# A change to a kernel

A Trainium2 kernel in Tile for eight cores. Each change is traced through the code before it is run; then its result is given, and at the end why.

## The inputs

From the reference program:

~~~python
D_MODEL = 1024
BATCH = 1
SEQ = 1024
DEPTH = 1
HEAD_DIM = 64
N_HEADS_A = 8
N_KV_A = 2
GQA_GROUP = N_HEADS_A // N_KV_A
N_HEADS_B = 8
WIDTH_A = N_HEADS_A * HEAD_DIM
WIDTH_B = N_HEADS_B * HEAD_DIM
KV_WIDTH_A = N_KV_A * HEAD_DIM
IN_WIDTH = WIDTH_A + 2 * KV_WIDTH_A + 3 * WIDTH_B
D_FF = 2816
CONV_WIDTH = 3
GRID_W = 64
ROPE_THETA = 10000.0
ROPE_AXIS_DIM = HEAD_DIM // 2
Q_BLOCK = 128
DIL_BLOCK = 64
DILATED_PATTERNS = ((128, 1), (512, 4), (2048, 16))
NORM_EPS = 1e-6
NEG_INF = -1e30
kernel_name = "hybrid_gqa_axialrope_dilated_alibi_convffn"
_drawn_inputs = setup_float32
def setup_float32(seed: int = 0) -> dict:
    key = jax.random.key(0)
    ks = jax.random.split(key, 16)
    f32 = jnp.float32
    def gain(k, n):
        return 1.0 + 0.05 * jax.random.normal(k, (n,), f32)
    return {
        "x": jax.random.normal(ks[0], (BATCH, SEQ, D_MODEL), f32),
        "norm1_g": gain(ks[1], D_MODEL),
        "w_in": jax.random.normal(ks[2], (D_MODEL, IN_WIDTH), f32) * D_MODEL ** -0.5,
        "qa_norm_g": gain(ks[3], HEAD_DIM),
        "ka_norm_g": gain(ks[4], HEAD_DIM),
        "qb_norm_g": gain(ks[5], HEAD_DIM),
        "kb_norm_g": gain(ks[6], HEAD_DIM),
        "outa_norm_g": gain(ks[7], WIDTH_A),
        "outb_norm_g": gain(ks[8], WIDTH_B),
        "w_out": jax.random.normal(ks[9], (WIDTH_A + WIDTH_B, D_MODEL), f32) * (WIDTH_A + WIDTH_B) ** -0.5,
        "norm2_g": gain(ks[10], D_MODEL),
        "w_up": jax.random.normal(ks[11], (D_MODEL, 2 * D_FF), f32) * D_MODEL ** -0.5,
        "conv_w": jax.random.normal(ks[12], (CONV_WIDTH, 2 * D_FF), f32) * CONV_WIDTH ** -0.5,
        "conv_b": 0.02 * jax.random.normal(ks[13], (2 * D_FF,), f32),
        "w_down": jax.random.normal(ks[14], (D_FF, D_MODEL), f32) * D_FF ** -0.5,
    }
def setup_float32(seed=0):
    import zlib
    import numpy as np
    out = dict(_drawn_inputs(seed))
    spreads = {}
    factors = {'conv_b': 4.717}
    for name, (base, spread) in spreads.items():
        noise = np.random.default_rng([zlib.crc32(name.encode()), seed]).standard_normal(out[name].shape)
        drawn = base * np.exp(spread * noise) if base else spread * noise
        out[name] = __import__('jax').numpy.asarray(drawn.astype(out[name].dtype))
    for name, factor in factors.items():
        out[name] = (out[name] * factor).astype(out[name].dtype)
    return out
def setup_inputs():
    return {k: jnp.asarray(v).astype(jnp.bfloat16) for k, v in setup_float32(0).items()}
~~~

## The kernel

This version passes the check below.

~~~python
import contextlib
import numpy as np
import concourse.bass as bass
from concourse import mybir
BF = mybir.dt.bfloat16
F32 = mybir.dt.float32
I32 = mybir.dt.int32
A = mybir.AluOpType
AF = mybir.ActivationFunctionType
AX = mybir.AxisListType
ET = mybir.EngineType
EPS = 1e-6
NEG = -1e30
LIMIT = 0x41A00000
GRP = [list(range(8))]
def input_shard_spec():
    return {}
def _bf16(a):
    return np.ascontiguousarray(a.astype(mybir.dt.np(BF)))
def _tables():
    rows = 1024 // 64
    row = np.repeat(np.arange(rows, dtype=np.float32), 64)
    col = np.tile(np.arange(64, dtype=np.float32), rows)
    inv = (np.float32(10000.0) ** (-np.arange(0, 32, 2, dtype=np.float32) / 32)).astype(np.float32)
    ar, ac = row[:, None] * inv[None], col[:, None] * inv[None]
    cr, sr, cc, sc = np.cos(ar), np.sin(ar), np.cos(ac), np.sin(ac)
    C = np.concatenate([cr, cr, cc, cc], 1)
    S = np.concatenate([-sr, sr, -sc, sc], 1)
    cs = np.stack([C, S], 1).reshape(8, 128, 2, 64).transpose(1, 2, 0, 3)
    p = np.arange(128)[:, None]
    b = np.zeros((8, 128, 640), np.float64)
    for h in range(8):
        slope = 2.0 ** (-(h + 1))
        d = np.arange(256)[None] - 64 - p
        b[h, :, :256] = np.where(np.abs(d) <= 64, -slope * np.abs(d), NEG)
        for i in range(3):
            d = np.arange(128)[None] + 128 * (1 - i) - p
            m = (np.abs(d) <= 64).astype(np.float64) + (d % 4 == 0)
            b[h, :, 256 + 128 * i : 384 + 128 * i] = np.where(
                m > 0, -slope * 4 * np.abs(d) + np.log(np.maximum(m, 1)), NEG
            )
    return _bf16(cs), _bf16(b), _bf16(np.exp(b)), _bf16(np.eye(128))
def kernel(tc, ins, outs):
    nc = tc.nc
    V, S, G, T = nc.vector, nc.scalar, nc.gpsimd, nc.tensor
    cs_np, bias_np, exp_np, id_np = _tables()
    d_cs = nc.inline_tensor(cs_np, name="rope_tab")
    d_bias = nc.inline_tensor(bias_np, name="bias_tab")
    d_exp = nc.inline_tensor(exp_np, name="expbias_tab")
    d_id = nc.inline_tensor(id_np, name="ident_tab")
    es = contextlib.ExitStack()
    def sbp(st, name, side="left", bufs=1):
        return st.enter_context(tc.sbuf_pool(name=name, bufs=bufs, side=side, reuse_waits="tile"))
    def psp(st, name, side="left", bufs=1):
        return st.enter_context(tc.psum_pool(name=name, bufs=bufs, side=side, reuse_waits="tile"))
    with es:
        cst = sbp(es, "cst")
        wts = sbp(es, "wts")
        ident = cst.tile([128, 128], BF, name="ident")
        vecT = cst.tile([128, 4, 44], F32, name="vecT")
        taps = cst.tile([128, 11, 4, 3, 33], BF, name="taps")
        gT = cst.tile([128, 3, 8], F32, name="gT")
        blk = cst.tile([128, 128], BF, name="blk")
        onesD = cst.tile([128, 128], BF, name="onesD")
        epsc = cst.tile([128, 1], F32, name="epsc")
        send = [cst.tile([128, 8, 66 + 2 * h], BF, name=f"send{h}") for h in range(2)]
        recv = [cst.tile([128, 8, 66 + 2 * h], BF, name=f"recv{h}") for h in range(2)]
        xown = [cst.tile([128, 8, 66 + 2 * h], BF, name=f"xown{h}") for h in range(2)]
        wout = wts.tile([128, 8, 1024], BF, name="wout")
        wup = [wts.tile([128, 8, 2, 256], BF, name=f"wup{i}") for i in range(11)]
        ea = contextlib.ExitStack()
        att = sbp(ea, "att", "right")
        pap = sbp(ea, "pap", "right", 5)
        eb = contextlib.ExitStack()
        p1 = sbp(eb, "p1")
        wk = sbp(eb, "wk", bufs=2)
        vec = att.tile([44, 4, 128], BF, name="vec")
        vg = att.tile([8, 3, 128], BF, name="vg")
        gq = p1.tile([128, 4, 64], BF, name="gq")
        gr = p1.tile([1, 4, 64], BF, name="gr")
        w_sb = p1.tile([128, 8, 6, 64], BF, name="w_sb")
        tab = p1.tile([128, 2, 8, 64], BF, name="tab")
        xT = p1.tile([128, 8, 1056], BF, name="xT")
        ropeC = p1.tile([128, 8, 2, 64], BF, name="ropeC")
        ropeS = p1.tile([128, 8, 2, 64], BF, name="ropeS")
        gsw = p1.tile([128, 2, 64], BF, name="gsw")
        ebt = att.tile([128, 640], BF, name="ebt")
        bias = att.tile([128, 640], BF, name="bias")
        def loadx(t):
            nc.sync.dma_start_transpose(
                out=xT[:, :, 16 + 128 * t : 144 + 128 * t], in_=ins["x"][0, 128 * t : 128 * t + 128, :]
            )
        S.preload_act_table_set("natural_log_exp_and_others")
        pida = nc.scalar.partition_id()
        loadx(0)
        G.dma_start(out=ident[:], in_=d_id[:])
        G.dma_start(out=vg[0:8, 0, :], in_=ins["norm1_g"].rearrange("(j p) -> j p", p=128))
        pid = nc.sync.partition_id()
        pidv = nc.vector.partition_id()
        wi = ins["w_in"]
        wqb = wi[:, 768:2304].rearrange("(k p) (i c) -> p k i c", p=128, i=3)
        wkv = wi[:, 512:768].rearrange("(k p) (i c) -> p k i c", p=128, i=2)
        wqa = wi[:, 0:512].rearrange("(k p) c -> p k c", p=128)
        pidg = nc.gpsimd.partition_id()
        for n in range(12):
            kk, i = n // 6, n % 6
            ks = slice(4 * kk, 4 * kk + 4)
            q, r = (nc.sync, pid) if n in (4, 5, 8, 9) else (G, pidg) if n in (6, 7) else (S, pida)
            if i == 0:
                src = wqa[:, ks, bass.ds(r * 64, 64)]
            elif i % 2:
                src = wqb[:, ks, i // 2, bass.ds(r * 64, 64)]
            else:
                src = wkv[:, ks, i // 2 - 1, bass.ds((r // 4) * 64, 64)]
            q.dma_start(out=w_sb[:, ks, i, :], in_=src)
        for n, g in enumerate(["qa_norm_g", "qb_norm_g", "ka_norm_g", "kb_norm_g"]):
            G.dma_start(out=gr[:, n, :], in_=ins[g][:].rearrange("(o d) -> o d", o=1))
        loadx(1)
        nc.sync.dma_start(out=tab[:], in_=d_cs[:])
        for t in range(2, 8):
            loadx(t)
        nc.sync.dma_start(out=ebt[:], in_=d_exp[bass.ds(pid, 1), :, :].rearrange("o p f -> (o p) f"))
        nc.sync.dma_start(out=bias[:], in_=d_bias[bass.ds(pid, 1), :, :].rearrange("o p f -> (o p) f"))
        wo = ins["w_out"].rearrange("(two r p) n -> two p r n", two=2, p=64)
        for r in range(0, 8, 2):
            for two in range(2):
                nc.sync.dma_start(out=wout[64 * two : 64 * two + 64, r : r + 2, :], in_=wo[two, :, r : r + 2, :])
        wu = ins["w_up"].rearrange("(k p) (g n) -> g p k n", p=128, g=2)
        for i in range(11):
            for g in range(2):
                for k in range(0, 8, 2):
                    nc.sync.dma_start(
                        out=wup[i][:, k : k + 2, g, :], in_=wu[g][:, k : k + 2, 256 * i : 256 * i + 256]
                    )
        ec = contextlib.ExitStack()
        with ea:
            qTA = att.tile([128, 1024], BF, name="qTA")
            kTA = att.tile([128, 1024], BF, name="kTA")
            qTB = att.tile([128, 1024], BF, name="qTB")
            kTB = att.tile([128, 1024], BF, name="kTB")
            vv = att.tile([128, 8, 4, 64], BF, name="vv")
            vB4 = att.tile([128, 8, 128], BF, name="vB4")
            cab = att.tile([128, 2], F32, name="cab")
            cmx = att.tile([128, 1], F32, name="cmx")
            can = att.tile([128, 2], F32, name="can")
            gmx = p1.tile([128, 4], F32, name="gmx")
            gB = p1.tile([128, 64], BF, name="gB")
            gBT = att.tile([128, 1], F32, name="gBT")
            man = lambda *e: tc.manual_schedule(engines=set(e))
            two = psp(es, "two", bufs=2)
            big = psp(ea, "big", "right", 2)
            po = psp(ea, "po", "right", 1)
            def bank():
                return two.tile([128, 512], F32, name="pt", tag="pt")
            def bankb():
                return two.tile([128, 8, 128], BF, name="ptb", tag="pt")
            def pair():
                return big.tile([128, 2, 512], F32, name="ps", tag="ps")
            def small(src, rows, n):
                ps = bankb()
                for s in range(n):
                    T.transpose(ps[:, s, 0:rows], src[0:rows, s, :], ident[0:rows, 0:rows])
                return ps[:, 0:n, 0:rows]
            def warm(n):
                ps = bank()
                for _ in range(n):
                    T.matmul(ps[:, 0:128], ident[:], ident[:], start=True, stop=True)
            kr = kTB[:].rearrange("d (m r) -> d r m", r=4)
            qr = qTB[:].rearrange("d (m r) -> d r m", r=4)
            WIN = [
                [(1, 0, 0), (2, 0, 256), (0, 1, 0), (3, 1, 192), (4, 1, 384)],
                [(5, 0, 0), (6, 0, 256), (7, 1, 0), (4, 1, 192), (3, 1, 384)],
            ]
            mx = att.tile([128, 32], F32, name="mx")
            nm = att.tile([1, 2, 1024], BF, name="nm")
            one = att.tile([1, 128], BF, name="one")
            mxb = att.tile([128, 24], BF, name="mxb")
            rc = att.tile([128, 512], F32, name="rc")
            rcb = rc[:].bitcast(BF).rearrange("p (a b) -> p a b", a=2)
            def span(h, t):
                lo, hi = max(128 * t - 64, 512 * h, 0), min(128 * t + 192, 512 * h + 512)
                return lo, hi, lo - 128 * t + 64
            class Attention:
                def __init__(self, h, slow, o=None):
                    self.h, self.slow, self.o, self.P = h, slow, o or [None, None], {}
                    self.nB = 0
                    self.steps = [("a", 0), ("a", 1), ("a", 2), ("b1", 0), ("b2", 0), ("a", 3)]
                    if h:
                        self.steps = [("b1", 0), ("b2", 0), ("a", 0), ("a", 1), ("a", 2), ("a", 3)]
                def scores(self, n, weigh=True, split=False):
                    kind, i = self.steps[n]
                    h, slow, q0 = self.h, self.slow, 512 * self.h
                    ps = None if split or slow else pair()
                    if slow:
                        return self.slow_scores(n)
                    P = pap.tile([128, 2, 512], BF, name="P", tag="P")
                    self.P[n] = P
                    f = lambda ap: ap.rearrange("p a b -> p (a b)")
                    if kind == "a":
                        for u in range(2):
                            t = 2 * i + u
                            o = bank() if split else ps[:, u, :]
                            T.matmul(o[:], kTA[:, 128 * t : 128 * t + 128], qTA[:, q0 : q0 + 512], start=True, stop=True)
                            if split:
                                S.activation(P[:, u, :], o[:], AF.Exp)
                        if not split:
                            S.activation(P[:], ps[:], AF.Exp)
                    elif kind == "b1":
                        for t, bk, off in WIN[h]:
                            lo, hi, e0 = span(h, t)
                            o = ps[:, bk, off : off + hi - lo]
                            T.matmul(o, kTB[:, 128 * t : 128 * t + 128], qTB[:, lo:hi], start=True, stop=True)
                        S.activation(f(P[:])[:, 0:960], f(ps[:])[:, 0:960], AF.Exp)
                    else:
                        for r in range(4):
                            for a in range(2):
                                o = ps[:, r // 2, 256 * (r % 2) + 128 * a : 256 * (r % 2) + 128 * a + 128]
                                T.matmul(
                                    o, kr[:, r, 128 * a : 128 * a + 128], qr[:, r, 128 * h : 128 * h + 128], start=True, stop=True
                                )
                        S.activation(P[:], ps[:], AF.Exp)
                    if weigh:
                        self.weigh(n)
                def slow_scores(self, n):
                    kind, i = self.steps[n]
                    h, q0 = self.h, 512 * self.h
                    P = self.P[n] = rcb
                    nmr = nm[:, 1].rearrange("o (m r) -> o r m", r=4)
                    def part(o, k, q, m, b=None):
                        T.matmul(o, k, q, start=True, stop=False)
                        if b is not None:
                            T.matmul(o, ident[:], b, start=False, stop=False)
                        T.matmul(o, one[0:1, 0:128], m, start=False, stop=True)
                    pq = pair()
                    for u in range(2):
                        ps = pq[:, u, :]
                        if kind == "a":
                            t = 2 * i + u
                            part(ps[:], kTA[0:64, 128 * t : 128 * t + 128], qTA[0:64, q0 : q0 + 512], nm[:, 0, q0 : q0 + 512])
                            w = 512
                        elif kind == "b1":
                            w = 0
                            for t, bk, off in WIN[h]:
                                if bk == u:
                                    lo, hi, e0 = span(h, t)
                                    w = off + hi - lo
                                    part(
                                        ps[:, off:w], kTB[0:64, 128 * t : 128 * t + 128], qTB[0:64, lo:hi], nm[:, 1, lo:hi],
                                        bias[:, e0 : e0 + hi - lo],
                                    )
                        else:
                            e0 = 256 + 128 * (1 - h)
                            w = 512
                            for r in (2 * u, 2 * u + 1):
                                for a in range(2):
                                    c = 256 * (r % 2) + 128 * a
                                    part(
                                        ps[:, c : c + 128], kr[0:64, r, 128 * a : 128 * a + 128],
                                        qr[0:64, r, 128 * h : 128 * h + 128], nmr[:, r, 128 * h : 128 * h + 128],
                                        bias[:, e0 + 128 * a : e0 + 128 * a + 128],
                                    )
                        S.activation(P[:, u, 0:w], ps[:, 0:w], AF.Exp)
                def weigh(self, n):
                    kind, h = self.steps[n][0], self.h
                    if self.slow or kind == "a":
                        return
                    P = self.P[n]
                    if kind == "b1":
                        V.tensor_tensor(
                            P[:, 0].rearrange("p (a b) -> p a b", a=2),
                            P[:, 0].rearrange("p (a b) -> p a b", a=2),
                            ebt[:, 0:256].unsqueeze(1).to_broadcast([128, 2, 256]),
                            A.mult,
                        )
                        for t, bk, off in WIN[h][2:]:
                            lo, hi, e0 = span(h, t)
                            o = P[:, bk, off : off + hi - lo]
                            V.tensor_tensor(o, o, ebt[:, e0 : e0 + hi - lo], A.mult)
                    else:
                        e0 = 256 + 128 * (1 - h)
                        g = lambda ap: ap.rearrange("p b (r c) -> p (b r) c", r=2)
                        V.tensor_tensor(g(P[:]), g(P[:]), ebt[:, e0 : e0 + 256].unsqueeze(1).to_broadcast([128, 4, 256]), A.mult)
                def to_b(self, out, lhsT, rhs):
                    self.nB += 1
                    T.matmul(out, lhsT, rhs, start=(self.nB == 1), stop=(self.nB == 13), skip_group_check=True)
                def values(self, n):
                    kind, i = self.steps[n]
                    w = 0 if kind == "a" else 1
                    if self.o[w] is None:
                        self.o[w] = po.tile([128, 512], F32, name=f"o{w}", tag=f"o{w}")
                    oA, oB = self.o
                    h, q0, P = self.h, 512 * self.h, self.P.pop(n)
                    f = lambda ap: ap.rearrange("p a d -> p (a d)")
                    if kind == "a":
                        for u in range(2):
                            t = 2 * i + u
                            T.matmul(oA[:], f(vv[:, t, 0:2, :]), P[:, u, :], start=(t == 0), stop=(t == 7))
                    elif kind == "b1":
                        for t, bk, off in WIN[h]:
                            lo, hi, _e = span(h, t)
                            self.to_b(oB[:, lo - q0 : hi - q0], f(vv[:, t, 2:4, :]), P[:, bk, off : off + hi - lo])
                    else:
                        ov = oB[:].rearrange("p (m r) -> p r m", r=4)
                        for r in range(4):
                            for a in range(2):
                                c = 256 * (r % 2) + 128 * a
                                self.to_b(ov[:, r, :], vB4[:, 2 * r + a, :], P[:, r // 2, c : c + 128])
                def all(self):
                    for n in range(6):
                        self.scores(n)
                        self.values(n)
            def maxima():
                V.memset(one[:], 1.0)
                for t in range(8):
                    for u in range(2):
                        ps = bank()
                        T.matmul(
                            ps[:], qTA[0:64, 128 * t : 128 * t + 128], kTA[0:64, 512 * u : 512 * u + 512], start=True, stop=True
                        )
                        V.reduce_max(mx[:, 2 * t + u : 2 * t + u + 1], ps[:], AX.X)
                    pb = bank()
                    lo, hi = max(128 * t - 64, 0), min(128 * t + 192, 1024)
                    e0 = lo - 128 * t + 64
                    n = hi - lo
                    T.matmul(pb[:, 0:n], qTB[0:64, 128 * t : 128 * t + 128], kTB[0:64, lo:hi], start=True, stop=False)
                    T.matmul(pb[:, 0:n], ident[:], bias[:, e0 : e0 + n], start=False, stop=True)
                    V.reduce_max(mx[:, 16 + t : 17 + t], pb[:, 0:n], AX.X)
                    pb = bank()
                    r, a = t // 2, t % 2
                    for b in range(2):
                        i = 1 - (b - a)
                        o = pb[:, 128 * b : 128 * b + 128]
                        T.matmul(
                            o, qr[0:64, r, 128 * a : 128 * a + 128], kr[0:64, r, 128 * b : 128 * b + 128], start=True, stop=False
                        )
                        T.matmul(o, ident[:], bias[:, 256 + 128 * i : 384 + 128 * i], start=False, stop=True)
                    V.reduce_max(mx[:, 24 + t : 25 + t], pb[:, 0:256], AX.X)
                m2 = mx[:, 0:16].rearrange("p (t u) -> p t u", u=2)
                V.tensor_tensor(mxb[:, 0:8], m2[:, :, 0], m2[:, :, 1], A.max)
                V.tensor_copy(mxb[:, 8:24], mx[:, 16:32])
                for i in range(3):
                    for u in range(2):
                        row = bank()[0:1, :]
                        for t in range(4):
                            k = 8 * i + 4 * u + t
                            T.matmul(row[:, 128 * t : 128 * t + 128], mxb[:, k : k + 1], ident[:], start=True, stop=True)
                        if i < 2:
                            V.tensor_scalar(nm[:, i, 512 * u : 512 * u + 512], row, -1.0, None, A.mult)
                        else:
                            nv = nm[:, 1].rearrange("o (m r) -> o r m", r=4)[:, 2 * u : 2 * u + 2]
                            V.scalar_tensor_tensor(nv, row.rearrange("o (r m) -> o r m", r=2), -1.0, nv, A.mult, A.min)
            def spare():
                i = len(spares) % 2
                spares.append(po.tile([128, 512], F32, name=f"o{i}", tag=f"o{i}"))
                return spares[-1]
            spares = []
            at_ = lambda w: slice(64 * w, 64 * w + 64)
            def flat(t):
                return t[:].rearrange("p a b -> p (a b)")[:, 0:512]
            def inverse(o, E):
                num, rb = flat(x1[1]), flat(hT[1])
                for w in range(2):
                    S.activation(rc[at_(w), :], o[w][at_(1 - w), :], AF.Ln)
                for w in range(2):
                    (S.copy if E is S else E.tensor_copy)(num[at_(w)], o[w][at_(w), :])
                S.activation(rb, rc[:], AF.Exp, scale=-1.0)
            def scaled(h):
                V.tensor_tensor(
                    send[h][:, :, 2:66],
                    flat(x1[1]).rearrange("p (t c) -> p t c", c=64),
                    flat(hT[1]).rearrange("p (t c) -> p t c", c=64),
                    A.mult,
                )
            psP, qns, psTs, chain, sxs = {}, {}, {}, {}, {}
            def squares(t):
                sx = sxs[t] = wk.tile([128, 8, 128], BF, name=f"sx{t % 2}")
                xt = xT[:, :, 16 + 128 * t : 144 + 128 * t]
                if t % 2:
                    S.activation(sx[:], xt, AF.Square)
                else:
                    (G if t else V).tensor_tensor(sx[:], xt, xt, A.mult)
            def project(t, k0=0, k1=8):
                if t % 2 == 0 and k0 == 0:
                    psP[t // 2] = pair()
                ps = psP[t // 2]
                for k in range(k0, k1):
                    T.matmul(
                        ps[:, t % 2, 0:384],
                        xT[:, k, 16 + 128 * t : 144 + 128 * t],
                        w_sb[:, k].rearrange("p i c -> p (i c)"),
                        start=(k == 0),
                        stop=(k == 7),
                        skip_group_check=True,
                    )
                if k1 == 8:
                    sx = sxs.pop(t)
                    for k in range(8):
                        T.matmul(
                            ps[:, t % 2, 384:385], sx[:, k], onesD[:, 0:1], start=False, stop=(k == 7), skip_group_check=True
                        )
            def norms1(tp):
                ps = psP[tp]
                mm = wk.tile([128, 2, 5], F32, name="mm")
                e2 = wk.tile([128, 2], F32, name="e2")
                m4 = wk.tile([128, 2, 4], F32, name="m4")
                sq = wk.tile([128, 2, 256], BF, name="sq")
                r5 = wk.tile([128, 2, 5], F32, name="r5")
                S.activation(sq[:], ps[:, :, 0:256], AF.Square)
                V.tensor_scalar(mm[:, :, 4], ps[:, :, 384], EPS, None, A.add)
                V.tensor_scalar(e2[:], ps[:, :, 384], EPS, EPS * EPS, A.mult, A.add)
                V.tensor_reduce(m4[:], sq[:].rearrange("p t (h d) -> p t h d", d=64), AX.X, A.add)
                V.scalar_tensor_tensor(
                    mm[:, :, 0:4], m4[:], 1.0 / 64, e2[:].unsqueeze(2).to_broadcast([128, 2, 4]), A.mult, A.add
                )
                chain[tp] = (mm, r5)
            def norms2(tp):
                mm, r5 = chain[tp]
                S.activation(mm[:], mm[:], AF.Ln)
                S.activation(r5[:], mm[:], AF.Exp, scale=-0.5)
            def norms3(tp):
                qn = qns[tp] = wk.tile([128, 2, 2, 2, 64], BF, name="qn")
                V.tensor_tensor(
                    qn[:].rearrange("p u n a d -> p u (n a) d"),
                    psP[tp][:, :, 0:256].rearrange("p u (h d) -> p u h d", d=64),
                    chain[tp][1][:, :, 0:4].unsqueeze(3).to_broadcast([128, 2, 4, 64]),
                    A.mult,
                )
                V.tensor_tensor(
                    vv[:, 2 * tp : 2 * tp + 2, 0:4:3, :],
                    psP[tp][:, :, 256:384].rearrange("p u (h d) -> p u h d", d=64),
                    chain[tp][1][:, :, 4:5].unsqueeze(3).to_broadcast([128, 2, 2, 64]),
                    A.mult,
                )
            def norms4(tp):
                t0 = 2 * tp
                t1 = wk.tile([128, 4, 64], BF, name="t1")
                qa = qns[tp][:, :, :, 0, :].rearrange("p u n d -> p (u n) d")
                V.tensor_tensor(t1[:], qa, ropeC[:, t0 : t0 + 2].rearrange("p u n d -> p (u n) d"), A.mult)
                t2 = wk.tile([128, 4, 64], BF, name="t2")
                hv = lambda ap: ap.rearrange("p u (b h i) -> p u b h i", b=2, h=2)
                for h in range(2):
                    V.tensor_tensor(
                        hv(t2[:])[:, :, :, h, :],
                        hv(qa)[:, :, :, 1 - h, :],
                        hv(ropeS[:, t0 : t0 + 2].rearrange("p u n d -> p (u n) d"))[:, :, :, h, :],
                        A.mult,
                    )
                V.tensor_tensor(qa, t1[:], t2[:], A.add)
            def turnq(tp):
                qn = qns[tp]
                psq = po.tile([128, 512], F32, name=f"o{tp % 2}", tag=f"o{tp % 2}")[:, 0:256].bitcast(BF)
                psq = psTs["q", tp] = psq.rearrange("p (n u c) -> p n u c", n=2, u=2)
                for u in range(2):
                    for n in range(2):
                        T.transpose(psq[:, n, u, :], qn[:, u, n].rearrange("p a d -> p (a d)"), ident[:])
            def evac(tp, which, E):
                psq = psTs["q", tp]
                cs = slice(256 * tp, 256 * tp + 256)
                B = which[1] == "B"
                src = psq[64 * B : 64 * B + 64, int(which[0] == "k")].rearrange("p t c -> p (t c)")
                dst = {"kA": kTA, "kB": kTB, "qA": qTA, "qB": qTB}[which][0:64, cs]
                if which == "kB":
                    if E is S:
                        S.mul(dst, src, gBT[64:128, 0:1])
                    else:
                        E.tensor_scalar(dst, src, gBT[64:128, 0:1], None, A.mult)
                elif E is S:
                    S.copy(dst, src)
                else:
                    E.tensor_copy(dst, src)
            def bound(p):
                if p == 1:
                    V.tensor_reduce(gmx[:], gq[:], AX.X, A.max, apply_absolute_value=True)
                elif p == 2:
                    V.scalar_tensor_tensor(cab[:], gmx[:, 0:2], 64 * 1.02, gmx[:, 2:4], A.mult, A.mult)
                    V.tensor_scalar(can[:], cab[:], -1.0, None, A.mult)
                    V.tensor_reduce(cmx[:], cab[:], AX.X, A.max)
                    V.tensor_scalar(kTA[64:65, :], qTA[64:65, :], can[64:65, 0:1], None, A.mult)
                    V.tensor_scalar(kTB[64:65, :], qTB[64:65, :], can[64:65, 1:2], None, A.mult)
            def classes(a):
                pv = psTs["v", a] = bank()[:, 0:256].rearrange("p (r d) -> p r d", r=4)
                for i in range(4):
                    for r in range(4):
                        T.matmul(
                            pv[32 * i : 32 * i + 32, r, :], ident[:, r:128:4], vv[:, 4 * a + i, 3, :], start=True, stop=True,
                            tile_position=(0, 32 * i),
                        )
            def evacv(a):
                V.tensor_copy(vB4[:].rearrange("p (r a) d -> p a r d", a=2)[:, a, :, 64:128], psTs.pop(("v", a)))
            def scale_w(E, k):
                w = w_sb[:, k].rearrange("p i c -> p (i c)")
                if E is S:
                    S.mul(w, w, gT[:, 0, k : k + 1])
                else:
                    E.tensor_scalar(w, w, gT[:, 0, k : k + 1], None, A.mult)
            with man(ET.PE, ET.Activation, ET.DVE, ET.Pool):
                V.memset(onesD[:], 1.0 / 1024)
                for t, c in ((qTA, 1.0), (qTB, 1.0), (kTA, 0.0), (kTB, 0.0)):
                    V.memset(t[64:128, :], c)
                V.memset(blk[:], 0.0)
                V.memset(blk[0:64, 0:64], 1.0 / 512)
                V.memset(blk[64:128, 64:128], 1.0 / 512)
                V.memset(epsc[:], EPS)
                G.memset(vv[:, :, 1:3, :], 1.0)
                G.memset(vB4[:, :, 0:64], 1.0)
                warm(2)
                V.tensor_copy(gT[:, 0:1, :], small(vg[:, 0:1, :], 8, 1))
                warm(22)
                for k in range(4):
                    scale_w(S if k == 1 else V, k)
                project(0, 0, 4)
                warm(4)
                squares(0)
                for k in range(4, 8):
                    scale_w(S if k == 6 else V, k)
                project(0, 4, 8)
                pg = bank()
                T.matmul(pg[:, 0:256], onesD[0:1, :], gr[:].rearrange("o n d -> o (n d)"), start=True, stop=True)
                pgv = pg[:, 0:256].rearrange("p (n d) -> p n d", d=64)
                V.tensor_scalar(gq[:, 0:2, :], pgv[:, 0:2, :], 128.0, None, A.mult)
                V.tensor_scalar(gq[:, 2:4, :], pgv[:, 2:4, :], 1024.0, None, A.mult)
                V.tensor_tensor(gB[:], gq[:, 1, :], gq[:, 3, :], A.mult)
                gv = gq[:].rearrange("p (n two) d -> p n two d", two=2)[:, :, 0, :]
                sw = lambda ap: ap.rearrange("p n (b h i) -> p (n b) h i", b=2, h=2)
                for h in range(2):
                    V.tensor_copy(
                        sw(gsw[:])[:, :, h, :],
                        gq[:].rearrange("p (n two) (b h i) -> p n two b h i", two=2, b=2, h=2)[:, :, 0, :, 1 - h, :],
                    )
                squares(1)
                G.memset(xT[:, :, 14:16], 0.0)
                G.memset(xT[:, :, 1040:1042], 0.0)
                for h in range(2):
                    G.memset(send[h][:], 0.0)
                squares(2)
                project(1)
                ps = bankb()
                T.transpose(ps[0:64, 0, :], gB[:], ident[:])
                G.dma_start(out=vg[0:8, 1, :], in_=ins["norm2_g"].rearrange("(j p) -> j p", p=128))
                G.dma_start(out=vg[0:8, 2, 0:64], in_=ins["outa_norm_g"].rearrange("(j p) -> j p", p=64))
                G.dma_start(out=vg[0:8, 2, 64:128], in_=ins["outb_norm_g"].rearrange("(j p) -> j p", p=64))
                G.dma_start(out=vec[0:44, 0:3, :], in_=ins["conv_w"].rearrange("w (j p) -> j w p", p=128))
                G.dma_start(out=vec[0:44, 3, :], in_=ins["conv_b"].rearrange("(j p) -> j p", p=128))
                for n in range(2):
                    V.tensor_tensor(ropeC[:, :, n, :], tab[:, 0], gv[:, n : n + 1, :].to_broadcast([128, 8, 64]), A.mult)
                for n in range(2):
                    V.tensor_tensor(ropeS[:, :, n, :], tab[:, 1], gsw[:, n : n + 1, :].to_broadcast([128, 8, 64]), A.mult)
                V.tensor_copy(gBT[64:128, :], ps[0:64, 0, 0:1])
                def spread(w):
                    for g in range(2):
                        for j in range(2):
                            G.tensor_copy(
                                taps[:, :, 2 * g + j, w, :],
                                vecT[:, w, 22 * g + j : 22 * g + 22 : 2].unsqueeze(2).to_broadcast([128, 11, 33]),
                            )
                att0 = Attention(0, False)
                for p in range(1, 4):
                    norms1(p - 1)
                    squares(2 * p + 1)
                    if p < 3:
                        squares(2 * p + 2)
                    project(2 * p)
                    if p == 2:
                        S.copy(gT[:, 1:3, :], small(vg[:, 1:3, :], 8, 2))
                        S.copy(vecT[:], small(vec[:], 44, 4))
                        for w in range(3):
                            spread(w)
                    if p > 1:
                        turnq(p - 2)
                    if p == 3:
                        classes(0)
                    norms2(p - 1)
                    if p > 1:
                        evac(p - 2, "kA", V)
                        evac(p - 2, "qA", S)
                        evac(p - 2, "qB", S)
                        evac(p - 2, "kB", S)
                    if p == 3:
                        evacv(0)
                    norms3(p - 1)
                    if p < 3:
                        bound(p)
                    norms4(p - 1)
                    project(2 * p + 1)
                cregm = nc.values_load(
                    cmx[0:1, 0:1].bitcast(I32),
                    engines=[ET.PE, ET.DVE],
                    skip_runtime_bounds_check_because="only compared with a constant",
                )
                creg = nc.values_load(
                    cmx[0:1, 0:1].bitcast(I32),
                    engines=[ET.PE, ET.Activation, ET.DVE],
                    skip_runtime_bounds_check_because="only compared with a constant",
                )
                norms1(3)
                att0.scores(0, split=True)
                turnq(2)
                evac(2, "kA", V)
                evac(2, "kB", V)
                norms2(3)
                att0.scores(1)
                norms3(3)
                att0.scores(2, split=True)
                norms4(3)
                att0.scores(3, False)
                turnq(3)
                evac(3, "kB", V)
                evac(3, "kA", S)
                evac(2, "qA", V)
                evac(2, "qB", V)
                evac(3, "qB", V)
                evac(3, "qA", V)
                cc = ec.enter_context(tc.collective(replica_groups=GRP, shared_outs=[recv[0][:], recv[1][:]], sems=2))
                with tc.If(cregm > LIMIT, preferred_fallthrough_block=False):
                    maxima()
                att0.scores(4, False)
                att0.scores(5)
                att0.values(0)
                att0.weigh(3)
                classes(1)
                evacv(1)
                att0.values(1)
                for h in range(2):
                    V.tensor_copy(xown[h][:], xT[:, :, bass.ds(pidv * 64 + 512 * h + 14, 66 + 2 * h)])
                att0.weigh(4)
                at = Attention(1, False, [bank(), bank()])
                at.scores(0)
                att0.values(2)
                at.scores(1)
            eb.close()
            ffl = sbp(es, "ffl")
            wdn = ffl.tile([128, 22, 1024], BF, name="wdn")
            wd = ins["w_down"].rearrange("(j p) n -> p j n", p=128)
            for j in range(22):
                for c in range(2):
                    nc.sync.dma_start(out=wdn[:, j, 512 * c : 512 * c + 512], in_=wd[:, j, 512 * c : 512 * c + 512])
            NT = [64, 66]
            NW = [66, 68]
            x1 = [ffl.tile([128, 8, 66 + 2 * h], BF, name=f"x1{h}") for h in range(2)]
            hT = [ffl.tile([128, 8, 66 + 2 * h], BF, name=f"hT{h}") for h in range(2)]
            sq1 = ffl.tile([128, 8, 68], BF, name="sq1")
            xg = ffl.tile([128, 8, 68], BF, name="xg")
            mixn = ffl.tile([128, 8, 68], BF, name="mixn")
            rr = [ffl.tile([128, 68], BF, name=f"rr{i}") for i in range(2)]
            rf = ffl.tile([128, 68], F32, name="rf")
            def rstd(h, ps, out):
                W = NW[h]
                S.activation(rf[:, 0:W], ps[:, 0:W], AF.Ln, bias=epsc[:])
                S.activation(out[:, 0:W], rf[:, 0:W], AF.Exp, scale=-0.5)
            def gain(k):
                return lambda n: gT[:, k, :].unsqueeze(2).to_broadcast([128, 8, n])
            def tail1(h, parts, new=bank):
                W = NW[h]
                rv = recv[h][:, :, 0:W]
                if 0 in parts:
                    if h:
                        S.activation(sq1[:, :, 0:W], rv, AF.Square)
                    else:
                        V.tensor_tensor(sq1[:, :, 0:W], rv, rv, A.mult)
                if 1 in parts:
                    (G if h else V).tensor_tensor(xg[:, :, 0:W], rv, gain(2)(W), A.mult)
                if 2 in parts:
                    ps = new()
                    for k in range(8):
                        T.matmul(ps[:, 0:W], blk[:], sq1[:, k, 0:W], start=(k == 0), stop=(k == 7))
                    rstd(h, ps, rr[0])
                    V.tensor_tensor(mixn[:, :, 0:W], xg[:, :, 0:W], rr[0][:, 0:W].unsqueeze(1).to_broadcast([128, 8, W]), A.mult)
            def tail2(h, m0, new=bank):
                W = NW[h]
                px = new()
                pv = px[:, 0 : 4 * W].rearrange("p (m w) -> p m w", m=4)
                for i in range(4):
                    m = m0 + i
                    for k in range(8):
                        T.matmul(pv[:, i, :], wout[:, k, 128 * m : 128 * m + 128], mixn[:, k, 0:W], start=(k == 0), stop=(k == 7))
                V.tensor_tensor(x1[h][:, m0 : m0 + 4, 0:W], pv, xown[h][:, m0 : m0 + 4, 0:W], A.add)
                xv = x1[h][:, m0 : m0 + 4, 0:W]
                S.activation(sq1[:, m0 : m0 + 4, 0:W], xv, AF.Square)
                (G if h else V).tensor_tensor(
                    xg[:, m0 : m0 + 4, 0:W], xv, gT[:, 1, m0 : m0 + 4].unsqueeze(2).to_broadcast([128, 4, W]), A.mult
                )
            def tail3(h):
                W = NW[h]
                ps = bank()
                for k in range(8):
                    T.matmul(ps[:, 0:W], onesD[:], sq1[:, k, 0:W], start=(k == 0), stop=(k == 7))
                rstd(h, ps, rr[1])
                V.tensor_tensor(hT[h][:, :, 0:W], xg[:, :, 0:W], rr[1][:, 0:W].unsqueeze(1).to_broadcast([128, 8, W]), A.mult)
            def halo(h):
                s = send[h]
                V.tensor_copy(s[:, 1:8, 0:2], s[:, 0:7, 64:66])
                if h:
                    V.tensor_copy(s[:, 0, 0:2], send[0][:, 7, 64:66])
                    V.tensor_copy(s[:, 0:7, 66:68], s[:, 1:8, 2:4])
            def exchange(h):
                inc = cc.remote_dma_broadcast_einops(
                    recv[h][:], send[h][:], remote_sem=cc.sems[h], rearrange="R p S f -> S p R f"
                )
                cc.wait_inc(cc.sems[h], inc, acquire=[recv[h][:]])
            with man(ET.PE, ET.Activation, ET.DVE):
                att0.values(3)
                att0.values(5)
                att0.values(4)
                with tc.If(creg > LIMIT, preferred_fallthrough_block=False):
                    Attention(0, True, att0.o).all()
                inverse(att0.o, V)
                scaled(0)
                halo(0)
                exchange(0)
                at.scores(2)
                at.values(0)
                at.scores(3)
                at.values(1)
                at.scores(4)
                tail1(0, (0, 1))
                at.values(2)
                at.scores(5)
                at.values(3)
                at.values(4)
                tail1(0, (2,), spare)
                at.values(5)
                with tc.If(creg > LIMIT, preferred_fallthrough_block=False):
                    Attention(1, True, at.o).all()
                inverse(at.o, S)
                tail2(0, 0, spare)
                tail2(0, 4, spare)
                scaled(1)
                halo(1)
                exchange(1)
        ec.close()
        ffr = sbp(es, "ffr", "right")
        fw = sbp(es, "fw", "right", 2)
        fc = sbp(es, "fc", "right", 12)
        fg = sbp(es, "fg", "right", 4)
        act = [ffr.tile([128, 22, 64 + 2 * h], BF, name=f"act{h}") for h in range(2)]
        yT = ffr.tile([128, 8, 66], BF, name="yT")
        osb = [ffr.tile([66, 1024], BF, name=f"osb{h}") for h in range(2)]
        pu = psp(es, "pu", "right", 3)
        pd = psp(es, "pd", "right", 1)
        held = {}
        half = []
        def add2():
            if half:
                h, i, c, m = half.pop()
                b = 22 + 2 * i
                if h == 0 or i in (6, 7, 9):
                    V.tensor_tensor(c[:], c[:], m[:, :, 2, :], A.add)
                    G.tensor_tensor(
                        c[:, 2:4], c[:, 2:4], vecT[:, 3, b : b + 2].unsqueeze(2).to_broadcast([128, 2, NT[h]]), A.add
                    )
                else:
                    V.tensor_tensor(c[:, 0:2], c[:, 0:2], m[:, 0:2, 2, :], A.add)
                    for j in range(2):
                        V.scalar_tensor_tensor(
                            c[:, 2 + j], m[:, 2 + j, 2, :], vecT[:, 3, b + j : b + j + 1], c[:, 2 + j], A.add, A.add
                        )
        ups = {}
        def upmm(h, i, k0=0, k1=8):
            W = NW[h]
            if k0 == 0:
                ups[h, i] = pu.tile([128, 512], F32, name="pu", tag="pu")
            pv = ups[h, i][:, 0 : 4 * W].rearrange("p (c w) -> p c w", c=4)
            src = xg if h == 0 and i < 3 else hT[h]
            for g in range(2):
                for j in range(2):
                    for k in range(k0, k1):
                        T.matmul(
                            pv[:, 2 * g + j, :],
                            wup[i][:, k, g, 128 * j : 128 * j + 128],
                            src[:, k, 0:W],
                            start=(k == 0 and (k1 == 8 or 2 * g + j == 0)),
                            stop=(k == 7),
                            skip_group_check=True,
                        )
        def up(h, i, then=None):
            W, n = NW[h], NT[h]
            raw = h == 0 and i < 3
            if (h, i) not in ups:
                upmm(h, i)
            pv = ups.pop((h, i))[:, 0 : 4 * W].rearrange("p (c w) -> p c w", c=4)
            u = fw.tile([128, 4, W], BF, name="u", tag="u")
            if raw:
                V.tensor_tensor(u[:], pv, rr[1][:, 0:W].unsqueeze(1).to_broadcast([128, 4, W]), A.mult)
            else:
                S.copy(u[:], pv)
            if then:
                then()
            m = fw.tile([128, 4, 3, n], BF, name="m", tag="m")
            ua = u[:]
            q = n // 2
            c = fc.tile([128, 4, n], BF, name="c", tag="c")
            halves = [(0, 2), (2, 4)] if (h, i) == (1, 10) else [(0, 4)]
            for a, b in halves:
                win = bass.AP(ua.tensor, ua.offset + a * W, [ua.ap[0], [W, b - a], [1, 3], [q, 2], [1, q]])
                V.tensor_tensor(
                    m[:, a:b].rearrange("p c t (r n) -> p c t r n", r=2),
                    win,
                    taps[:, i, a:b, :, 0:q].unsqueeze(3).to_broadcast([128, b - a, 3, 2, q]),
                    A.mult,
                )
            if h == 0 or i == 0:
                add2()
            for a, b in halves:
                V.tensor_tensor(c[:, a:b], m[:, a:b, 0, :], m[:, a:b, 1, :], A.add)
            held[h, i] = c
            half.append((h, i, c, m))
            if h:
                add2()
        def glu(h, i):
            n = NT[h]
            c = held.pop((h, i))
            ge = fg.tile([128, 2, n], BF, name="ge", tag="ge")
            for j in range(2):
                b = 2 * i + j
                S.activation(ge[:, j], c[:, j], AF.Gelu_apprx_tanh, bias=vecT[:, 3, b : b + 1])
            E = V if (h, i) == (1, 10) else G
            E.tensor_tensor(act[h][:, 2 * i : 2 * i + 2, :], c[:, 2:4], ge[:], A.mult)
        d0 = pd.tile([128, 8, 64], F32, name="d0")
        d1 = [pd.tile([128, 512], F32, name=f"d1{i}") for i in range(2)]
        g1 = [(d1[0][:], 0), (d1[1][:], 4), (d0[:].rearrange("p m w -> p (m w)"), 6)]
        g1 = [g1[0]] * 4 + [g1[1]] * 2 + [g1[2]] * 2
        dv = [
            [d0[:, m, :] for m in range(8)],
            [t[:, 66 * (m - b) : 66 * (m - b) + 66] for m, (t, b) in enumerate(g1)],
        ]
        def down(h, j, m0=0, m1=8):
            for m in range(m0, m1):
                first = j == 0 and (m == 0 or (h == 1 and m in (4, 6)))
                T.matmul(
                    dv[h][m], wdn[:, j, 128 * m : 128 * m + 128], act[h][:, j, :], start=first, stop=(j == 21), skip_group_check=True
                )
        def rows(h, m0, m1):
            n = NT[h]
            if h == 0:
                src = d0[:, m0:m1, :]
            else:
                src = g1[m0][0][:, 0 : 66 * (m1 - m0)].rearrange("p (m w) -> p m w", w=66)
            V.tensor_tensor(yT[:, m0:m1, 0:n], src, x1[h][:, m0:m1, 1 : 1 + n], A.add)
        def cols(h, m0, m1):
            n = NT[h]
            ps = bankb()
            w = 128 * (m1 - m0)
            for m in range(m0, m1):
                T.transpose(ps[0:n, m - m0, :], yT[:, m, 0:n], ident[:])
            dst, src = osb[h][0:n, 128 * m0 : 128 * m1], ps[0:n].rearrange("p m c -> p (m c)")[:, 0:w]
            if h and m0:
                V.tensor_copy(dst, src)
            else:
                S.copy(dst, src)
        M = (ET.PE, ET.Activation, ET.DVE, ET.Pool)
        out = outs[0][0]
        pend = []
        def step(h, i, glus, keep=0, then=None):
            up(h, i, then)
            for _ in range(glus):
                if len(pend) > keep:
                    glu(*pend.pop(0))
            pend.append((h, i))
        with man(*M):
            upmm(0, 0, 0, 4)
            upmm(0, 1, 0, 4)
            upmm(0, 0, 4, 8)
            tail3(0)
            upmm(0, 1, 4, 8)
            upmm(0, 2)
            for i in range(11):
                if i == 9:
                    upmm(0, 9)
                    tail3(1)
                step(0, i, 0 if i < 10 else 2)
                if i == 0:
                    tail1(1, (0, 1))
                if i == 3:
                    tail1(1, (2,))
                if i in (6, 7):
                    tail2(1, 4 * (i - 6))
            for i in range(3):
                step(1, i, 2)
                if i == 2:
                    for j in range(3):
                        down(0, j)
        all0 = wout[0:64]
        all1 = [wup[c][0:66].rearrange("p k g n -> p k (g n)") for c in range(3)]
        with tc.collective(replica_groups=GRP, shared_outs=[all0] + all1, sems=5) as c2, man(*M):
            def gather(dst, src, i):
                inc = c2.remote_dma_broadcast_einops(dst, src, remote_sem=c2.sems[i], repeat="R p f -> S p R f")
                c2.wait_inc(c2.sems[i], inc, acquire=[dst])
            def half_out(c):
                cs = slice(512 * c, 512 * c + 512)
                cols(0, 4 * c, 4 * c + 4)
                dst = all0[:, :, cs]
                gather(dst, osb[0][0:64, cs], c)
                nc.sync.dma_start(out=out[63:511, cs].rearrange("(r p) d -> p r d", p=64), in_=dst[:, 1:8, :])
                nc.sync.dma_start(out=out[0:63, cs], in_=dst[1:64, 0, :])
            for i in range(3, 8):
                step(1, i, 2)
                for j in range(3 * i - 6 + (i > 3), 3 * i - 2):
                    down(0, j)
            upmm(1, 8)
            for j in range(19, 22):
                down(0, j)
            rows(0, 0, 4)
            rows(0, 4, 8)
            step(1, 8, 2)
            upmm(1, 9, 0, 4)
            half_out(0)
            upmm(1, 9, 4, 8)
            step(1, 9, 2, 0, lambda: half_out(1))
            step(1, 10, 2)
            while pend:
                glu(*pend.pop(0))
            def send_out(c, m0, m1):
                cs = slice(128 * m0, 128 * m1)
                dst = all1[c][:, :, 0 : 128 * (m1 - m0)]
                gather(dst, osb[1][0:66, cs], 2 + c)
                nc.sync.dma_start(out=out[512:1024, cs].rearrange("(r p) d -> p r d", p=64), in_=dst[1:65])
                S.dma_start(out=out[511:512, cs], in_=dst[0:1, 0, :])
            for j in range(20):
                down(1, j, 0, 4)
            for j in range(20, 22):
                down(1, j, 0, 4)
            rows(1, 0, 4)
            for j in range(11):
                down(1, j, 4, 6)
            cols(1, 0, 4)
            send_out(0, 0, 4)
            for j in range(11, 22):
                down(1, j, 4, 6)
            rows(1, 4, 6)
            for j in range(8):
                down(1, j, 6, 8)
            cols(1, 4, 6)
            send_out(1, 4, 6)
            for j in range(8, 22):
                down(1, j, 6, 8)
            rows(1, 6, 8)
            cols(1, 6, 8)
            send_out(2, 6, 8)
~~~

## The check

Each version is built for the chip and then run in the instruction-level simulator with its race detector on. The run must end, and the outputs must be finite and agree with the reference within bounds. A version can fail by a data race, a semaphore race, a deadlock, NaN or inf, wrong values, a read of memory that it has not written, or a refusal by the build. The simulator fills memory that was never written with NaN and refuses most reads of bytes that still belong to an earlier tile. Tile gives a tile its slot at its first write; tiles of one tag take their slots in the order in which the code first writes them, while other ready work may be reordered; a deadlock over slots is found when the kernel is built.

## Change 1, to the kernel above

~~~diff
--- before.py
+++ after.py
@@ -823,9 +823,13 @@
             [d0[:, m, :] for m in range(8)],
             [t[:, 66 * (m - b) : 66 * (m - b) + 66] for m, (t, b) in enumerate(g1)],
         ]
+        def last():
+            t = pu.tile([128, 512], F32, name="pu", tag="pu")
+            g1[7] = (t[:], 7)
+            dv[1][7] = t[:, 0:66]
         def down(h, j, m0=0, m1=8):
             for m in range(m0, m1):
-                first = j == 0 and (m == 0 or (h == 1 and m in (4, 6)))
+                first = j == 0 and (m == 0 or (h == 1 and m in (4, 6, 7)))
                 T.matmul(
                     dv[h][m], wdn[:, j, 128 * m : 128 * m + 128], act[h][:, j, :], start=first, stop=(j == 21), skip_group_check=True
                 )
@@ -881,7 +885,7 @@
                         down(0, j)
         all0 = wout[0:64]
         all1 = [wup[c][0:66].rearrange("p k g n -> p k (g n)") for c in range(3)]
-        with tc.collective(replica_groups=GRP, shared_outs=[all0] + all1, sems=5) as c2, man(*M):
+        with tc.collective(replica_groups=GRP, shared_outs=[all0] + all1, sems=6) as c2, man(*M):
             def gather(dst, src, i):
                 inc = c2.remote_dma_broadcast_einops(dst, src, remote_sem=c2.sems[i], repeat="R p f -> S p R f")
                 c2.wait_inc(c2.sems[i], inc, acquire=[dst])
@@ -911,7 +915,7 @@
                 glu(*pend.pop(0))
             def send_out(c, m0, m1):
                 cs = slice(128 * m0, 128 * m1)
-                dst = all1[c][:, :, 0 : 128 * (m1 - m0)]
+                dst = all1[min(c, 2)][:, :, 128 * (c == 3) : 128 * (c == 3) + 128 * (m1 - m0)]
                 gather(dst, osb[1][0:66, cs], 2 + c)
                 nc.sync.dma_start(out=out[512:1024, cs].rearrange("(r p) d -> p r d", p=64), in_=dst[1:65])
                 S.dma_start(out=out[511:512, cs], in_=dst[0:1, 0, :])
@@ -927,12 +931,20 @@
             for j in range(11, 22):
                 down(1, j, 4, 6)
             rows(1, 4, 6)
-            for j in range(8):
-                down(1, j, 6, 8)
+            for j in range(16):
+                down(1, j, 6, 7)
             cols(1, 4, 6)
             send_out(1, 4, 6)
-            for j in range(8, 22):
-                down(1, j, 6, 8)
-            rows(1, 6, 8)
-            cols(1, 6, 8)
-            send_out(2, 6, 8)
+            for j in range(16, 22):
+                down(1, j, 6, 7)
+            rows(1, 6, 7)
+            last()
+            for j in range(16):
+                down(1, j, 7, 8)
+            cols(1, 6, 7)
+            send_out(2, 6, 7)
+            for j in range(16, 22):
+                down(1, j, 7, 8)
+            rows(1, 7, 8)
+            cols(1, 7, 8)
+            send_out(3, 7, 8)
~~~

### Trace

1. The hunks, in order.
   - a) New `last()`: allocates a `[128, 512]` F32 tile under tag `pu` of pool `pu` (PSUM, 3 slots) and rebinds `g1[7]` and `dv[1][7]`.
   - b) `down`: `first` is now also true for h = 1, m = 7, j = 0.
   - c) The second collective goes from 5 to 6 semaphores.
   - d) `send_out`: `dst` for c = 3 is `all1[2]` at columns 128 to 255; c = 0, 1, 2 start at column 0.
   - e) The tail: m = 6 and m = 7 are computed, evacuated, transposed and sent separately, with c = 2 and c = 3. `last()` is called between them.

2. PSUM space. `two` has 2 banks, `pu` 3. `pd` has `d0` (8 x 64 x 4 = 2048 bytes, one bank) and two `d1` tiles. That is 8 of 8 banks. `last()` opens no new tag and its tile is 512 x 4 = 2048 bytes, the size of the other `pu` tiles, so the pool stays at 3 banks.

3. Can the new tile obtain a slot? `upmm` allocates when `k0 == 0`: 11 for h = 0 and 11 for h = 1, 22 in all. The new tile is the 23rd, and its first write is `down(1, 0, 7, 8)`. The last three before it are (1,8), (1,9) and (1,10), each read once in `up` by `S.copy(u[:], pv)`. All three `step` calls stand before the `send_out` definition, so their readers precede the new write on PE's ordered stream. None of these copies waits on anything in the new tail. The slot wait ends, and no slot cycle arises.

4. Names. `g1[7] = ...` and `dv[1][7] = ...` are item assignments, so the enclosing lists change without a `nonlocal`. Before the call, `dv[1][7]` still points at `d0` columns 66 to 131. Does any `down` with m = 7, h = 1 run earlier? The earlier calls are (0,4), (4,6) and (6,7); m = 7 first runs after `last()`. Nothing is split between the old and new address.

5. Accumulation for m = 6. At j = 0, `first` is true, so the flag clears `has_written` over the whole `d0` bank, as the PSUM page of the Trainium skill describes, and overwrites columns 0 to 65. Trips j = 1 to 15 add; j = 16 to 21 add, with stop at 21. 16 + 6 = 22 trips, each j once. Nothing else writes this bank between j = 15 and j = 16: `cols(1, 4, 6)` goes to a `pt` tile. The older h = 0 sums in `d0` were read by `rows(0, 0, 4)` and `rows(0, 4, 8)`, traced before this write, so Tile's write-after-read dependency orders them.

6. Accumulation for m = 7. The old version relied on m = 6 clearing the bits of a shared bank. Now m = 7 sits alone in a `pu` bank that holds old bits and sums. Without its own clear, j = 0 would add onto a stale up-projection wherever an old bit is still set. The tuple `(4, 6, 7)` makes `first` true, so j = 0 overwrites columns 0 to 65 and clears the bank. j = 1 to 15 add, then j = 16 to 21. In `down(0, ...)` the added condition is guarded by `h == 1`, so h = 0, m = 7 keeps start False in `d0`, where the m = 0 start must be the only one.

7. Could the clear for m = 7 destroy m = 4, 5 or 6? They occupy `d1[1]` and `d0`, other banks. Live tiles of `pu` and `pd` do not share a bank.

8. Reads by `rows`. `rows(1, 6, 7)` takes `g1[6]` = flat `d0`, columns 0 to 65, viewed `[128, 1, 66]`. `rows(1, 7, 8)` takes `g1[7][0][:, 0:66]`, exactly the written columns, so columns 66 to 511 of the new tile are never read. The other input is `x1[1][:, 7:8, 1:67]` of width 68, in bounds. One PSUM operand plus one SBUF operand on VectorE is legal. While VectorE reads `d0`, PE writes the `pu` bank: no collision.

9. `cols`. For (6, 7), one transpose fills `ps[0:66, 0, :]`, w = 128, and `osb[1][0:66, 768:896]` is written by VectorE because m0 is nonzero. For (7, 8) it is 896:1024. Source columns 0 to 127 are fully written by the transpose. There is one more `pt` tile in a 2-slot tag; each is released by its copy, so the third simply waits for the first's copy.

10. Destinations. `all1[2]` is `[66, 8, 512]`. c = 2 covers 0:128, c = 3 covers 128:256; together they are the 256 columns formerly sent at once. `min(3, 2)` avoids an index error. The region was already in `shared_outs`. Sources `osb[1]` 768:896 and 896:1024 are disjoint, so VectorE filling the second does not touch what the first remote DMA still reads.

11. Semaphores. `gather(dst, ..., 2 + c)` uses indices 2, 3, 4 and 5, with 0 and 1 in `half_out`; `sems=6` admits index 5. Each index carries one broadcast and one wait, so arrivals of c = 3 from a fast core cannot fill the count for c = 2. That was the likeliest semaphore mistake, and `sems=6` excludes it.

12. Do the waits block each other? `S.dma_start` for c = 2 needs data from all cores. Afterwards ScalarE has no part in m = 7: `cols(1, 7, 8)` copies on VectorE. Every core issues its c = 2 send before anything that awaits c = 2, so no cross-core cycle forms. The inner workings of `wait_inc` are not printed.

13. Output DMAs. Rows 512:1024 and row 511, columns 768:896 and 896:1024, are disjoint. Runs shrink to 256 bytes; the Trainium skill's DMA page says transfers below 512 B are read-modify-written, listing this under line rate and not giving the granule. Named byte ranges do not overlap, so this is a cost on what is printed. The `acquire=[dst]` slices match what each output DMA reads.

14. Weighing. The riskiest new access is the accumulation of m = 7 in a recycled `pu` bank; `m in (4, 6, 7)` closes it, while `2 + c` with `sems=6` closes the extra exchange. No fault was found; the residue is the unprinted collective helper. The forecast is that the version will pass.

Verdict before the run: it passes the check (chance of passing: 91 in 100).

### Result

The version passed the check.

## Why change 1 passed

A near version failed with a data race:

~~~text
concourse.bass_interp.WorkerRaceCondition: Worker process crashed during simulation: 1 (exit code 1), 2 (exit code 1), 3 (exit code 1), 4 (exit code 1), 5 (exit code 1), 6 (exit code 1), 7 (exit code 1), 8 (exit code 1)
Worker 1 raised bass_rust.RaceCondition: Multi-core race on wup3_117: prior op issued by core 0, current op issued by core 4 (detected on core 0)
WRITE(wup3_117) without proper synchronization with prior op READ(wup3_117) which is core 0 PE instruction #1867, but this WRITE is only synchronized with core 0 PE instructions through #1810.
[cut]
~~~

From that version to this one:

~~~diff
--- before.py
+++ after.py
@@ -885,5 +885,5 @@
                         down(0, j)
         all0 = wout[0:64]
-        all1 = [wup[c][0:66].rearrange("p k g n -> p k (g n)") for c in range(4)]
+        all1 = [wup[c][0:66].rearrange("p k g n -> p k (g n)") for c in range(3)]
         with tc.collective(replica_groups=GRP, shared_outs=[all0] + all1, sems=6) as c2, man(*M):
             def gather(dst, src, i):
@@ -916,5 +916,5 @@
             def send_out(c, m0, m1):
                 cs = slice(128 * m0, 128 * m1)
-                dst = all1[c][:, :, 0 : 128 * (m1 - m0)]
+                dst = all1[min(c, 2)][:, :, 128 * (c == 3) : 128 * (c == 3) + 128 * (m1 - m0)]
                 gather(dst, osb[1][0:66, cs], 2 + c)
                 nc.sync.dma_start(out=out[512:1024, cs].rearrange("(r p) d -> p r d", p=64), in_=dst[1:65])
~~~

The riskiest place was where the fourth exchange lands. Peers write it straight into a core's weight buffer, so in this kernel the local matmul reads of the bytes that they write must precede the opening of the collective that offers it through `shared_outs=[all0] + all1`.

This version keeps `for c in range(3)`, so of the `wup` buffers only `wup[0]` to `wup[2]` are offered. Their last readers are the `upmm(1, 0)` to `upmm(1, 2)` of `for i in range(3): step(1, i, 2)`, traced before the `with`. The fourth send shares `all1[2]` through `128 * (c == 3)`: columns 0:128 and 128:256, disjoint.

The near version offered four `wup` buffers and sent c = 3 to `all1[3]`, which is `wup[3]`. That buffer is still read by `step(1, 3, 2)`, the first trip of `for i in range(3, 8)` inside the `with`. The message fits: a WRITE to `wup3_117` issued by core 4 against core 0's PE read #1867, likely one of those matmuls, ordered only through #1810.

The rule comes from the message and the code: the remote write was ordered only after earlier PE reads of the receiver, not after one issued inside the collective. The local `wait_inc` cannot help, because it orders this core's later accesses, not a peer's write against this core's reads. `sems=6` gives index 5 its own count.

The trace in hindsight. Step 10 reached the deciding line, "The region was already in `shared_outs`", but did not ask when `wup[2]` was last read; the answer is `step(1, 2, 2)`, before the `with`.

Step 3 is false in "their readers precede the new write on PE's ordered stream": the readers are `S.copy(u[:], pv)` on ScalarE, so Tile's slot wait orders them. Step 12 is false in "ScalarE has no part in m = 7": `send_out(3, 7, 8)` issues `S.dma_start` for row 511.

Step 12 rested on the collective helper, left out. The pass settles for the simulator the doubts about the recycled bank, the sixth semaphore and the small output DMAs; their behaviour on the chip was not run.

To carry over. When a change adds a remote destination that reuses a weight buffer, find the last local read of the old weights in the bytes that peers write on the receiving cores, and check that it stands before the signal that allows those writes, here the opening of the collective that lists the buffer in `shared_outs`.
